# A change to a kernel

A Trainium2 kernel in raw Bass. Each change is traced through the code before it is run; then its result is given, and at the end why.

## The inputs

From the reference program:

~~~python
D_MODEL = 2048
BATCH = 1
SEQ = 256
DEPTH = 1
GMLP_WIDTH = 1024
GMLP_GROUPS = 8
GMLP_GROUP_DIM = GMLP_WIDTH // GMLP_GROUPS
CHUNK = 128
ATTN_HEADS = 8
HEAD_DIM = 128
ATTN_WIDTH = ATTN_HEADS * HEAD_DIM
Q_LORA_RANK = 512
IDX_HEADS = 16
IDX_HEAD_DIM = 64
IDX_ROPE_DIM = 32
INDEX_TOPK = 256
QUERY_BLOCK = 128
ROPE_THETA = 10000.0
FFN_HIDDEN = -(-8 * D_MODEL // (3 * 256)) * 256
N_MOD = 6
NORM_EPS = 1e-6
COL_UV = 0
COL_QLAT = COL_UV + 2 * GMLP_WIDTH
COL_K = COL_QLAT + Q_LORA_RANK
COL_V = COL_K + ATTN_WIDTH
COL_KIDX = COL_V + ATTN_WIDTH
COL_IDXW = COL_KIDX + IDX_HEAD_DIM
COL_GATE = COL_IDXW + IDX_HEADS
IN_COLS = COL_GATE + 2 * D_MODEL
DEPTH_2 = 2
N_A_LAYERS = DEPTH_2 // 2
N_B_LAYERS = DEPTH_2 - N_A_LAYERS
RMS_EPS = 1e-6
E_A = D_MODEL
POOL_WINDOWS = (2, 4, 8, 16)
N_POOL_GROUPS = len(POOL_WINDOWS)
POOL_GROUP_DIM = E_A // N_POOL_GROUPS
HEADS_PER_GROUP = D_MODEL // HEAD_DIM
DILATED_PAIRS = ((128, 1), (512, 4), (2048, 16))
NEG_INF = -1e30
def setup_inputs(seed=0):
    out = dict(first_inputs(seed))
    for name, value in second_inputs(seed + 1).items():
        if name != "x":
            out[name + "_2"] = value
    return out
def setup_inputs(seed=0):
    import zlib
    import numpy as np
    out = dict(_drawn_inputs(seed))
    spreads = {}
    factors = {'gmlp_ln_b': 8.0, 'kidx_ln_b': 5.438, 'norm_kv_2': 3.58, 'norm_b_2': 3.432}
    for name, (base, spread) in spreads.items():
        noise = np.random.default_rng([zlib.crc32(name.encode()), seed]).standard_normal(out[name].shape)
        drawn = base * np.exp(spread * noise) if base else spread * noise
        out[name] = __import__('jax').numpy.asarray(drawn.astype(out[name].dtype))
    for name, factor in factors.items():
        out[name] = (out[name] * factor).astype(out[name].dtype)
    return out
~~~

## The kernel

This version passes the check below. Parts that the changes do not touch are left out, as marked.

~~~python
from contextlib import ExitStack, contextmanager
import numpy as np
import concourse.bass as bass
from concourse import mybir
F32 = mybir.dt.float32
F32R = mybir.dt.float32r
BF16 = mybir.dt.bfloat16
ALU = mybir.AluOpType
ACT = mybir.ActivationFunctionType
AX_X = mybir.AxisListType.X
P = 128
TT = 2
T = TT * P
D = 2048
KD = D // P
N = 512
UNIT = 1024
RING = 4
GW = 1024
HEADS1, HEADS2, HD = 8, 16, 128
# ... lines 21 to 26 left out
NG = 3
# ... lines 28 to 44 left out
Q_HEADS = 4
Q_TILES = HEADS2 // Q_HEADS * NG
# ... lines 47 to 53 left out
HALF_TILES = KD // 2
# ... lines 55 to 81 left out
START_SLOTS, LATE_SLOTS = 6, 4
# ... lines 83 to 85 left out
LATE_SUMS = [LATE[b * KD + KD - 1] + 3 * half for b in range(LATE_WIDE) for half in range(2)]
# ... lines 87 to 94 left out
TILES_BEFORE_OUT_A = TILES_BEFORE_DOWN + 4 + 8
TILES_BEFORE_OUT_B = TILES_BEFORE_OUT_A + 4 + 8 + Q_TILES + 4
TURNED_BEFORE_FFN = 2 + KD // 2 + 2 * 4
KX_COPIED = KD // 2 + 1
# ... lines 99 to 111 stand in the diff
    def at(self, name, div=1):
        n = self.n.get(name, 0) // div
        step = self.steps.get(name, 0)
        if self.turn is None or not step:
            return n
        assert step % div == 0
        return self.turn * (step // div) + n
    def up(self, name, k=1, div=1):
        self.n[name] = self.n.get(name, 0) + k
        return self.at(name, div)
# ... lines 122 to 125 left out
    def loop(self, engine, turns, **steps):
        first = dict(self.n)
        self.steps = steps
        with engine.Fori(0, turns) as turn:
            self.turn = turn
            yield turn
        self.turn, self.steps = None, {}
        done = {k: v - first.get(k, 0) for k, v in self.n.items() if v != first.get(k, 0)}
        assert done == steps, (done, steps)
        for k, s in steps.items():
            self.n[k] = first.get(k, 0) + turns * s
def two_blocks(nc, x_in, fm_in, row_in, table_in, mask1_in, mask2_in, pool_in, ws_in, kidx_in,
               wa, wb, wc, out):
    with ExitStack() as ctx:
        def sem(name):
            return ctx.enter_context(nc.semaphore(name))
        top = [nc.sbuf_base + 127 & ~127]
        def sb(name, shape, dt=F32, at=None):
            size = int(np.prod(shape[1:])) * (2 if dt == BF16 else 4)
            if at is None:
                at = top[0] + 31 & ~31
                top[0] = at + size
            return nc.alloc_sbuf_tensor_at(name, shape, dt, offset=at)
        raw = sb("raw", [P, RING, UNIT])
# ... lines 150 to 154 left out
        tok = sb("tok", [P, 2, TT, N])
# ... lines 156 to 162 left out
        ropeC = sb("ropeC", [P, TT, HD])
        ropeS = sb("ropeS", [P, TT, HD])
# ... lines 165 to 180 left out
        h_at = top[0]
        Hh = sb("Hh", [P, KD, T], F32R)
        Hl = sb("Hl", [P, KD, T], F32R)
        free = top[0]
        KB = 1024
# ... lines 186 to 231 left out
        late_raw = [sb(f"late_raw{i}", [P, UNIT], at=at) for i, at in enumerate(
            (q_at, q_at + 4 * KB, x_at, x_at + 8 * KB))]
        hidh = sb("hidh", [P, FK, T], F32R, at=free)
        hidl = sb("hidl", [P, FK, T], F32R, at=free + FK * T * 4)
        macc_end = sb("macc_end", [P, UNIT], at=free + 2 * FK * T * 4)
        fmix = sb("fmix", [P, TT, D], at=h_at)
        gm2 = sb("gm2", [P, D], at=h_at + 16 * KB)
        zh = sb("zh", [P, KD, T], F32R, at=free)
        zl = sb("zl", [P, KD, T], F32R, at=free + 16 * KB)
        hbh = sb("hbh", [P, KD, T], F32R, at=free + 32 * KB)
        hbl = sb("hbl", [P, KD, T], F32R, at=free + 48 * KB)
        top[0] = free + 64 * KB
        u = sb("u", [P, TT, N])
        ph = sb("ph", [P, 4, T], F32R)
        pl = sb("pl", [P, 4, T], F32R)
# ... lines 247 to 253 stand in the diff
        top[0] = free + 64 * KB
# ... lines 255 to 261 stand in the diff
            end1, top[0], free + 2 * FK * T * 4 + UNIT * 4, nc.sbuf_usable_end)
        acc = ctx.enter_context(nc.psum_tensor("acc", [P, 4, N], F32))
        tb = ctx.enter_context(nc.psum_tensor("tb", [P, 4, N], F32))
# ... lines 265 to 285 left out
        acc_free = [sem(f"acc_free{i}") for i in range(4)]
        tb_free = [sem(f"tb_free{i}") for i in range(4)]
        tok_ready = sem("tok_ready")
# ... lines 289 to 294 stand in the diff
        hid_split = sem("hid_split")
        u_turned = sem("u_turned")
        u_taken = sem("u_taken")
# ... lines 298 to 321 left out
        s_ready = sem("s_ready")
# ... lines 323 to 361 left out
        blocks_out = sgt[:].rearrange("p a (j m) -> p (a j) m", j=2)
# ... lines 363 to 367 left out
        def _(sp):
            sp.dma_start(fm[:], fm_in).then_inc(fm_loaded, 16)
            c = Counts()
            def load(src):
# ... lines 372 to 377 left out
                sp.dma_start(raw[:, s, 0:src.shape[-1]], src).then_inc(raw_loaded[s], 16)
# ... lines 379 to 426 left out
        def _(pool):
# ... lines 428 to 454 left out
            for n in range(FT):
                pool.wait_ge(hid_blocks, n + 1)
                for i in range(4):
# ... lines 458 to 463 stand in the diff
            def split(units, n_wide=UNIT):
                for _ in range(units):
                    n = 4 * 80 if c.n.get("unit", 0) in NARROW else n_wide
                    c.up("raw", MODS.get(c.n.get("unit", 0), 0))
                    r, s = c.slot("raw", RING), c.slot("unit", RING)
                    act.wait_ge(raw_loaded[r], c.at("raw", RING) * 16 + 16)
                    c.up("raw")
                    act.wait_ge(unit_used, c.at("unit") + 1)
                    act.activation(hi[:, s, 0:n], raw[:, r, 0:n], ACT.Copy).then_inc(hi_ready, 1)
                    c.up("unit")
            def split_to(unit, n=UNIT):
                split(unit - c.n.get("unit", 0), n)
# ... lines 476 to 493 left out
            def copy_tile(dst, k):
                for b in range(2):
                    act.wait_ge(tr_copy, c.up("copy"))
                    act.activation(dst[:, cols(k + 2 * b, 2), :], tb[:, b, :].rearrange("p (k t) -> p k t", k=2),
                                   ACT.Copy).then_inc(tb_free[b], 1)
            def read_out(dst_of, pair, func=ACT.Copy, scaled=False):
                for tt in range(TT):
                    ins = act.activation(dst_of(tt), acc[:, 2 * pair + tt, :], func,
                                         scale=rstd[:, tt:tt + 1] if scaled else 1.0)
                    ins.then_inc(acc_free[2 * pair + tt], 1)
# ... lines 504 to 517 left out
            def store_gate(i):
                act.wait_ge(row_ready, c.up("row"))
                act.activation(gate_row[:], tb[0:KD, 2, 0:P], ACT.Copy).then_inc(row_copied, 1)
                act.wait_ge(row_copied, i + 1)
                act.sem_inc(tb_free[2], 1)
# ... lines 523 to 535 left out
            def put_by(part):
                finished(4 if part == 0 else 2 + 2 * part + 1)
                for tt in range(TT):
                    b = 2 * (part % 2) + tt
                    act.activation(part_at(part, tt), acc[:, b, :], ACT.Copy).then_inc(acc_free[b], 1)
# ... lines 541 to 543 left out
            def scale_first():
# ... lines 545 to 548 left out
                act.activation(Hh[:, 0:2, :], xnT[:, 0:2, :], ACT.Copy).then_inc(in_hi, 1)
# ... lines 550 to 554 left out
            def scale_in(q):
# ... lines 556 to 560 left out
                act.activation(Hh[:, 4 * q:4 * q + 4, :], xnT[:, 4 * q:4 * q + 4, :], ACT.Copy).then_inc(in_hi, 1)
# ... lines 562 to 570 left out
            for n in (slice(0, D // 2), slice(D // 2, D)):
                for tt in range(TT):
                    act.activation(xn[:, tt, n], x[:, tt, n], ACT.Copy, scale=rstd[:, tt:tt + 1]).then_inc(start_normed, 1)
            for k in range(KD // 2):
                act.wait_ge(tr_copy, c.up("copy"))
                act.activation(xnT[:, 2 * k:2 * k + 2, :], tb[:, k % 3, :].rearrange("p (k t) -> p k t", k=2), ACT.Copy)\
                    .then_inc(tb_free[k % 3], 1)
            for b in range(3):
                act.wait_ge(tb_free[b], 1 + len(range(b, KD // 2, 3)))
# ... lines 580 to 613 left out
            act.activation(kxT[0:80, :], tb[0:80, 2, 0:T], ACT.Copy).then_inc(tb_free[2], 1)
            split_to(K3B)
            act.wait_ge(tr_copy, c.up("copy"))
            act.activation(kx[:], tb[:, 2, 0:TT * 80].rearrange("p (t n) -> p t n", t=TT), ACT.Copy).then_inc(tb_free[2], 1)
# ... lines 618 to 633 left out
            act.wait_ge(tr_copy, c.up("copy"))
            act.activation(kT2[0:64, 0, :], tb[0:64, 2, 0:T], ACT.Copy)
            act.activation(kT2[64:128, 1, :], tb[64:128, 2, 0:T], ACT.Copy).then_inc(tb_free[2], 1)
# ... lines 637 to 658 left out
            for upto in range(GATES0 + 10, MERGE0 + 6):
# ... lines 660 to 669 left out
                if since_turn == 0 and 0 <= turn_of < HEADS1:
                    act.wait_ge(tr_copy, c.up("copy"))
                    act.activation(pt1[:], tb[:, 1, 0:384], ACT.Copy).then_inc(tb_free[1], 1)
# ... lines 673 to 709 left out
            act.wait_ge(half_done, c.up("half"))
# ... lines 711 to 749 left out
            def hidden_hi(n, turned):
                act.wait_ge(hid_turned, turned)
                for tt in range(TT):
                    act.activation(hidh[:, cols(n * 4, 4), tt * P:(tt + 1) * P].rearrange("p k (i t) -> p k i t", i=4),
                                   turned_half(tt), ACT.Copy).then_inc(hid_hi, 1)
# ... lines 755 to 780 left out
            for tt in range(TT):
                if tt == 0:
                    act.wait_ge(half_done, c.up("half"))
# ... lines 784 to 800 left out
            for kt in range(2):
                act.wait_ge(tr_split, c.up("split"))
                act.activation(Hh[:, kt, :], tb[:, kt, 0:T], ACT.Copy, scale=vec("norm_a", kt)).then_inc(first_normed, 1)
# ... lines 804 to 836 left out
            with c.loop(act, 2, unit=16, raw=16, split=4, acc0=1, acc1=1) as i:
                for e in range(2):
                    split(7)
                    n = c.up(f"acc{e}")
                    for tt in range(TT):
                        act.wait_ge(acc_free[2 * e + tt], n + 1)
                        act.activation(x[:, tt, cols((i * 2 + e) * N, N)], tok[:, e, tt, :], ACT.Copy)
                        ins = act.activation(junk[:, tt, :], tok[:, e, tt, :], ACT.Square, accum_out=ssqp[:, tt, cols(i * 2 + e, 1)])
# ... lines 845 to 849 left out
                        take_hi(hbh, k, b, lambda j: vec("norm_b", k + j))
                        if b == 0:
                            split(1)
# ... lines 853 to 873 stand in the diff
                    act.wait_ge(att_ready, c.up("att"))
                    ins = act.activation(att2[:, at], att2[:, at], ACT.Exp, bias=nmax[:, tt:tt + 1],
                                         accum_out=esum[:, tt:tt + 1])
                ins.then_inc(exp_ready, 1)
            def take_keys(head):
                split_to(SCORES_AT[head] + 3 + 4)
                act.wait_ge(tr_copy, c.up("copy"))
                act.activation(pt2[:], tb[:, 3, 0:384], ACT.Copy).then_inc(tb_free[3], 1)
            def gate(i):
# ... lines 883 to 922 stand in the diff
            gate(3)
            take_hi_tile(Hh, 12)
            act.wait_ge(s_ready, HEADS1 + HEADS2)
            act.wait_ge(s_ready, HEADS1 + HEADS2)
            for i in range(2):
                act.dma_start(nf[:, i * GW:(i + 1) * GW], row_in[2 + i].partition_broadcast(P)).then_inc(row_loaded, 16)
            c.n["acc0"] = c.n["acc1"] = TILES_BEFORE_OUT_B // 2
# ... lines 930 to 953 left out
        def _(dve):
            c = Counts()
            def chain(ins):
                ins.then_inc(dve_chain, 1)
                dve.wait_ge(dve_chain, c.up("chain"))
            def split(units, n_wide=UNIT):
                for _ in range(units):
                    n = 4 * 80 if c.n.get("unit", 0) in NARROW else n_wide
                    if c.n.get("unit", 0) in TAKES:
                        add_up_block()
                    for q, kt in START_AT.get(c.n.get("unit", 0), ()):
                        start_unit(q, kt)
                    if c.n.get("unit", 0) in LATE:
                        late_unit(LATE.index(c.n["unit"]))
                    r, s = c.slot("raw", RING), c.slot("unit", RING)
                    dve.wait_ge(hi_ready, c.up("unit"))
                    dve.tensor_tensor(lo[:, s, 0:n], raw[:, r, 0:n], hi[:, s, 0:n].bitcast(F32), ALU.subtract)\
                        .then_inc(unit_split, 1)
                    c.up("raw")
            def split_to(unit, n=UNIT):
                split(unit - c.n.get("unit", 0), n)
            def tile_done(ahead=RING):
                dve.wait_ge(unit_used, c.at("unit") + (RING - ahead))
            def late_unit(i):
# ... lines 978 to 992 left out
                else:
                    s = c.slot("raw", RING)
                    dve.wait_ge(raw_loaded[s], c.at("raw", RING) * 16 + 16)
# ... lines 996 to 1013 left out
            def gated_gain(gate, gain):
                dve.tensor_tensor(fG[:], modfm[:, gate:gate + KD], vec(gain, 0, KD), ALU.mult).then_inc(gate_ready, 1)
# ... lines 1016 to 1026 left out
            def base_of(tt):
                chain(dve.tensor_reduce(ssq[:, tt], ssqp[:, tt, 0:3], AX_X, ALU.add))
# ... lines 1029 to 1031 left out
            def sum_squares(parts=4):
                chain(dve.tensor_reduce(ssq[:], ssqp[:, :, 0:parts], AX_X, ALU.add))
            def layer_norm_stats(src, chunks):
                for tt in range(TT):
                    for i, chunk in enumerate(chunks):
                        ins = dve.bn_stats(stats[:, tt, i, :], src(tt, chunk))
                chain(ins)
                for tt in range(TT):
                    ins = dve.bn_aggr(mv[:, tt, :], stats[:, tt, 0:len(chunks), :])
                chain(ins)
# ... lines 1042 to 1048 stand in the diff
                for tt in range(TT):
                    at, tmp, o = h4(src(tt) if src else acc[:, 2 * pair + tt, 0:width]), h4(sgt[:, tt, 0:width]), h4(dst(tt))
                    ins = dve.tensor_tensor(tmp[:, :, 0:half], at[:, :, half:rot], spread(sin[:, tt, 0:half]), ALU.mult)
                    if tt == 1:
                        chain(ins)
                    dve.tensor_tensor(tmp[:, :, half:rot], at[:, :, 0:half], spread(sin[:, tt, half:rot]), ALU.mult)
                    ins = dve.tensor_tensor(o[:, :, 0:rot], at[:, :, 0:rot], spread(cos[:, tt, 0:rot]), ALU.mult)
                    if rot < dim:
                        ins = dve.tensor_copy(o[:, :, rot:dim], at[:, :, rot:dim])
                    if src is None:
                        ins.then_inc(acc_free[2 * pair + tt], 1)
                for tt in range(TT):
                    tmp, o = h4(sgt[:, tt, 0:width]), h4(dst(tt))
# ... lines 1062 to 1068 stand in the diff
                                            src_hi[:, cols(k, 2), :].bitcast(F32), ALU.subtract)
                else:
                    for j in range(2):
                        ins = dve.scalar_tensor_tensor(dst[:, cols(k + j, 1), :], tb[:, b:b + 1, j * T:(j + 1) * T], gain(j),
                                                       src_hi[:, cols(k + j, 1), :].bitcast(F32), ALU.mult, ALU.subtract)
                if last:
                    ins.then_inc(tb_free[b], 1)
            def take_lo_tile(dst, src_hi, k, gain=None, banks=(0, 1)):
                for i, b in enumerate(banks):
                    dve.wait_ge(tr_hi, c.up("hi"))
                    take_lo(dst, src_hi, k + 2 * i, b, gain and (lambda j, i=i: gain(2 * i + j)))
            def masked_scores(att, parts, tokens):
                for dst, scores, mask, free in parts:
                    ins = dve.scalar_tensor_tensor(dst, scores, SCALE, mask, ALU.mult, ALU.add)
                    if free is not None:
                        ins.then_inc(free, 1)
# ... lines 1085 to 1105 left out
            def start_rows(m):
                half, s = m // HALF_TILES, m % START_SLOTS
# ... lines 1108 to 1129 left out
            def start_base(i):
                pair = pair_of(i)
                dve.wait_ge(mod_summed, i + 1)
                dve.tensor_tensor(pair(modfm[:, 0:8]), pair(tb[:, 3, BASE_COLS:BASE_COLS + 8]), pair(vec("b_mod", 0, 8)), ALU.add)                    .then_inc(mod_based, 1)
            def start_pair_input(i):
                k = 2 * i
                pair = pair_of(i)
# ... lines 1137 to 1165 left out
            for b in range(3):
                dve.wait_ge(tb_free[b], 1 + len(range(b, KD // 2, 3)))
# ... lines 1168 to 1176 left out
            dve.tensor_tensor(Hl[:, 0:2, :], xnT[:, 0:2, :], Hh[:, 0:2, :].bitcast(F32), ALU.subtract).then_inc(in_split, 1)
# ... lines 1178 to 1180 left out
            def add_part(q, part, pair, last):
                dve.wait_ge(unit_used, RING + last + 1)
                for tt in range(TT):
                    dve.wait_ge(acc_free[2 * (part % 2) + tt], part // 2 + 2)
                    dve.tensor_tensor(part_at(part, tt), acc[:, 2 * pair + tt, :], part_at(part, tt), ALU.add)                        .then_inc(acc_free[2 * pair + tt], 1)
# ... lines 1186 to 1203 left out
            for tt in range(TT):
                dve.tensor_scalar(tok[:, 0, tt, :], tb[:, tt, :], rstd[:, tt:tt + 1], None, ALU.mult)\
                    .then_inc(tb_free[tt], 1)
# ... lines 1207 to 1216 left out
            dve.wait_ge(tb_free[2], 1 + len(range(2, KD // 2, 3)) + 2)
# ... lines 1218 to 1226 left out
            def turn_query(t):
                split_to(QI3 + 4 * t + 5)
                tile_done(3)
                dve.wait_ge(tr_copy, TOK_TURNED[t])
                dve.wait_ge(tok_ready, t + 2)
# ... lines 1232 to 1236 left out
            def add_uv(part):
# ... lines 1238 to 1240 left out
                dve.sem_inc(uv_summed, 1)
# ... lines 1242 to 1245 left out
            keys = (slice(T, T + P), slice(0, T))
# ... lines 1247 to 1277 left out
            def gate_u(first):
                for g in range(first, first + 4):
# ... lines 1280 to 1285 left out
                    if g % 2 == 1:
                        ins.then_inc(tb_free[b], 1)
# ... lines 1288 to 1310 left out
            def attended(head):
                dve.wait_ge(o_ready, c.up("o"))
                for tt in range(TT):
                    ins = dve.tensor_scalar(O1[:, tt, cols(head * HD, HD)], tb[:, 2, tt * P:(tt + 1) * P],
                                            resum[:, tt:tt + 1], None, ALU.mult)
                ins.then_inc(tb_free[2], 1)
            for head in range(HEADS1 + 1):
                if head < HEADS1:
                    split_to(HEAD_AT[head] + 5)
                    dve.wait_ge(tr_copy, COPIES_BEFORE_K2 - HEADS1 + head)
                    dve.wait_ge(s_ready, c.up("s"))
# ... lines 1322 to 1340 left out
            def merge_b(j):
# ... lines 1342 to 1349 left out
                ins.then_inc(tok_ready, 1)
# ... lines 1351 to 1361 left out
            def gated_tile(dst, gains, pair, col):
                dve.wait_ge(gate_loaded, 16 if gains is gm1 else 32)
                for tt in range(TT):
                    dve.wait_ge(evac, c.up("evac"))
                    dve.tensor_tensor(dst[:, tt, cols(col, N)], acc[:, 2 * pair + tt, :], gains[:, cols(col, N)], ALU.mult)\
                        .then_inc(acc_free[2 * pair + tt], 1)
# ... lines 1368 to 1417 left out
            split_x(0).then_inc(tb_free[0], 1)
            dve.sem_inc(tb_free[1], 1)
            split(1)
            for k in range(1, KD // 2):
# ... lines 1422 to 1425 left out
                split_x(k).then_inc(tb_free[(k + 1) % 4], 1)
# ... lines 1427 to 1435 left out
            def hidden(units=6):
                split(units)
                tile_done(2)
                for tt in range(TT):
                    dve.tensor_tensor(tok[:, 0, tt, :], acc[:, 2 + tt, :], sgt[:, tt, :], ALU.mult).then_inc(acc_free[2 + tt], 1)
# ... lines 1441 to 1450 stand in the diff
                hidden_lo(n - 1, TT * (n - 1))
                hidden()
            add_bias(GATE_F, KD)
            gated_gain(GATE_F, "g_post_ffn")
            with c.loop(dve, FT - FFN_MOD, unit=16, raw=16, hidden=1) as n:
# ... lines 1456 to 1484 left out
            for kt in range(2):
                dve.wait_ge(first_normed, kt + 1)
                dve.scalar_tensor_tensor(Hl[:, kt, :], tb[:, kt, 0:T], vec("norm_a", kt), Hh[:, kt, :].bitcast(F32),
                                         ALU.mult, ALU.subtract).then_inc(tb_free[kt], 1)
# ... lines 1489 to 1501 left out
            def pooled_group(g, first=8):
# ... lines 1503 to 1508 left out
                for b in range(2):
                    dve.sem_inc(tb_free[2 + b], 1)
# ... lines 1511 to 1530 left out
                for tt in range(TT):
                    dve.tensor_tensor(tok[:, 1, tt, :], tb[:, 2 + tt, :], sgt[:, tt, :], ALU.mult).then_inc(tb_free[2 + tt], 1)
# ... lines 1533 to 1537 left out
            with c.loop(dve, 2, unit=16, raw=16, hi=4) as i:
                for e in range(2):
# ... lines 1540 to 1545 left out
                    for b in range(2):
                        k = t * 4 + 2 * b
                        dve.wait_ge(tr_hi, c.up("hi"))
                        take_lo(Hl, Hh, k, b, lambda j: vec("norm_kv", k + j), last=False)
# ... lines 1550 to 1553 left out
            dve.wait_ge(evac, c.up("evac", 4))
            sum_squares()
            rms(D)
            for table in (ropeC, ropeS):
# ... lines 1558 to 1578 stand in the diff
                by_group = lambda ap: ap.rearrange("p (g t) -> p g t", t=P)
                masked_scores(att2, (
                    (att2[:, 0:2 * T], tb[:, 0, :], mask2[:, 0:2, :].rearrange("p g t -> p (g t)"), tb_free[0]),
                    (att2[:, 2 * T:S1], tb[:, 1, 0:T], mask2[:, 2, :], tb_free[1]),
                    (att2[:, S1:S1 + P], tb[:, 2, 0:P], mask2[:, 0, P:T], None),
                    (by_group(att2[:, S1 + P:]), by_group(tb[:, 2, P:NG * P]), mask2[:, 1:, P:T], tb_free[2])),
                    ((1, slice(0, S1)), (0, slice(S1, S1 + NG * P))))
                dve.wait_ge(exp_ready, c.up("exp"))
                dve.reciprocal(resum[:], esum[:])
                for g in range(1, NG):
                    for at, w in ((0, T), (S1, P)):
                        ins = dve.tensor_tensor(att2[:, at:at + w], att2[:, at:at + w], att2[:, at + g * w:at + (g + 1) * w],
                                                ALU.add)
                        if g == 1 and at:
                            chain(ins)
                ins.then_inc(p_ready, 1)
            def attended(head):
                split_to(SCORES_AT[head] + 4 + 4)
                dve.wait_ge(o_ready, c.up("o"))
                for tt in range(TT):
                    ins = dve.tensor_scalar(O2[:, tt, cols(head * HD, HD)], tb[:, 2, tt * P:(tt + 1) * P], resum[:, tt:tt + 1],
                                            None, ALU.mult)
                ins.then_inc(tb_free[2], 1)
            def gated(i):
                split_to(GATE_B + 8 * i + 12)
                for tt in range(TT):
                    dve.wait_ge(acc_free[2 * (i % 2) + tt], (TILES_BEFORE_OUT_B - 4 + i) // 2 + 2)
                    ins = dve.tensor_tensor(tok[:, 0, tt, :], O2[:, tt, i * N:(i + 1) * N], sgt[:, tt, :], ALU.mult)
                ins.then_inc(tok_ready, 1)
# ... lines 1608 to 1644 stand in the diff
            take_lo_tile(Hl, Hh, 12)
            for i in range(3):
                split(8)
                tile_done()
# ... lines 1649 to 1660 left out
            for tt in range(TT):
                if tt == 0:
                    dve.wait_ge(half_done, c.up("half"))
# ... lines 1664 to 1672 left out
        def _(pe):
            c = Counts()
            pe.sem_inc(unit_used, RING)
            pe.sem_inc(mod_read, 2)
            pe.sem_inc(hi_ready, FIRST_UNITS)
            pe.sem_inc(unit_split, FIRST_UNITS)
            for b in range(4):
                pe.sem_inc(acc_free[b], 1)
                pe.sem_inc(tb_free[b], 1)
# ... lines 1682 to 1692 left out
            def open_tile(pair, n=N):
                for tt in range(TT):
                    pe.wait_ge(acc_free[2 * pair + tt], c.at(f"acc{pair}") + 1)
                c.up(f"acc{pair}")
                return lambda tt: acc[:, 2 * pair + tt, 0:n]
            def unit(dst, h, l, k, kts, n, first, last, between=None):
# ... lines 1699 to 1701 left out
                pe.wait_ge(unit_split, c.at("raw"))
# ... lines 1703 to 1705 left out
            def tile(h, l, pair, units, n=N, kts=2, k=0, dst=None, before={}, after={}, between=None):
                if dst is None:
                    dst = open_tile(pair, n)
                for i in range(units):
                    if i in before:
                        before[i]()
                    unit(dst, h, l, k + kts * i, kts, n, i == 0, i == units - 1, between if i == 0 else None)
                    if i in after:
                        after[i]()
# ... lines 1715 to 1739 left out
            def read_out(pair):
                for tt in range(TT):
                    pe.wait_ge(acc_free[2 * pair + tt], c.at(f"acc{pair}") + 1)
            def taken(*banks):
                for b in banks:
                    pe.wait_ge(tb_free[b], c.at(f"tb{b}") + 1)
# ... lines 1746 to 1748 left out
            def transpose_pair(src, b, done):
# ... lines 1750 to 1753 left out
                ins.then_inc(done, 1)
# ... lines 1755 to 1757 left out
            def transpose_tok(slot, done):
                transpose_tile(lambda tt: tok[:, slot, tt, :], done)
            def turned(slot, done=tr_copy):
                pe.wait_ge(tok_ready, c.up("tok"))
                transpose_tok(slot, done)
# ... lines 1763 to 1788 left out
            def sum_rows(m):
                half, s = m // HALF_TILES, m % START_SLOTS
# ... lines 1791 to 1797 left out
            def sum_half(half):
                pe.wait_ge(mod_used, start_used((half + 1) * HALF_TILES))
# ... lines 1800 to 1819 left out
            def index_unit(q):
# ... lines 1821 to 1823 left out
                pe.wait_ge(unit_split, c.at("raw"))
# ... lines 1825 to 1877 left out
            def index_weights():
# ... lines 1879 to 1881 left out
                ins.then_inc(tr_copy, 1)
# ... lines 1883 to 1885 left out
            def index_keys():
# ... lines 1887 to 1890 left out
                ins.then_inc(tr_copy, 1)
# ... lines 1892 to 1936 left out
            def scores(head):
                fill(0)
                pe.matmul(tb[:, 0, 0:T], qT[:, head, P:T], kT[:, head, :], start=True, stop=True)
                pe.matmul(tb[:, 0, T:T + P], qT[:, head, 0:P], kT[:, head, 0:P], start=True, stop=True)\
                    .then_inc(s_ready, 1)
            def key_major(head):
# ... lines 1943 to 1946 left out
                ins.then_inc(tr_copy, 1)
            def output(head):
# ... lines 1949 to 1953 left out
                pe.matmul(tb[:, 2, HD:2 * HD], pt1[:, P:T], vh(1), start=False, stop=True).then_inc(o_ready, 1)
# ... lines 1955 to 1971 left out
            def turn_y(k):
                if k < 4:
                    src = lambda tt, j: z[:, tt, GW + (2 * k + j) * P:GW + (2 * k + j + 1) * P]
                else:
                    if k % 2 == 0:
                        taken(2)
                    src = lambda tt, j: O1[:, tt, (2 * k - 8 + j) * P:(2 * k - 7 + j) * P]
# ... lines 1979 to 2020 left out
            tile(Hh, Hl, 0, 8, before={k: (lambda k=k: pe.wait_ge(*split_by[k])) for k in range(KD // 2)},
                 after={k: (lambda k=k: turn_x(k + 3)) for k in range(KD // 2 - 3)})
# ... lines 2023 to 2027 left out
            for t in range(4):
                if t == 0:
                    tile(hidh, hidl, 0, FK // 2, before={i: (lambda n=n: pe.wait_ge(hid_split, n)) for i, n in ((0, FT - 1), (FK // 2 - 2, FT))},
                         after={1: lambda: gate_rows_out(1)})
# ... lines 2032 to 2069 left out
            pooling_group(0, before={k: (lambda k=k: pe.wait_ge(*split_by[k])) for k in range(KD // 2)},
                          after={k: (lambda k=k: turn_x3(k + 3)) for k in range(KD // 2 - 3)},
                          between=lambda: pe.wait_ge(*second_x3))
            with c.loop(pe, 3, unit=20, raw=20, acc0=1, acc1=1, tb0=1, tb1=1, tb2=2, tb3=2) as g:
                pooling_group(g + 1, after={1: last_group})
            with c.loop(pe, 2, unit=16, raw=16, acc0=1, acc1=1, tb0=2, tb1=2):
                for e in range(2):
# ... lines 2077 to 2079 left out
                        transpose_tok(1 - e, tr_split)
                    tile(zh, zl, e, 8, before={6: split_now}, after={1: last_tile})
            def last_out():
# ... lines 2083 to 2105 stand in the diff
                fill(3)
                S1 = NG * T
                for i, at in enumerate((0, P, S1)):
                    ins = pe.transpose(tb[:, 3, i * P:(i + 1) * P], att2[:, at:at + P], ident[:])
                ins.then_inc(tr_copy, 1)
            def output(head):
                taken(3)
                fill(2)
                vh = lambda tt: v2[:, tt, head * HD:(head + 1) * HD]
                pe.matmul(tb[:, 2, 0:HD], pt2[:, T:T + P], vh(0), start=True, stop=True)
                pe.matmul(tb[:, 2, HD:2 * HD], pt2[:, 0:P], vh(0), start=True, stop=False)
                pe.matmul(tb[:, 2, HD:2 * HD], pt2[:, P:T], vh(1), start=False, stop=True).then_inc(o_ready, 1)
            def attention_after(unit):
                for head in range(HEADS2):
                    if unit == SCORES_AT[head] + 3:
# ... lines 2121 to 2129 stand in the diff
                if unit in GATE_TURNED_AT:
                    turned(0, tr_split)
            for t in range(Q_TILES + 4):
                tile(hbh, hbl, t % 2, 8, after={i: (lambda u=QB + 8 * t + i: attention_after(u)) for i in range(8)})
            for t in range(4):
                if t == 0:
                    tile(Hh, Hl, 0, 8, before={6: split_now}, after={1: lambda: turned(0, tr_split)})
                elif t < 3:
                    tile(Hh, Hl, t % 2, 8)
                else:
                    tile_by_halves(Hh, Hl, 1, 8)
# ... lines 2141 to 2145 left out
def _rope(dim):
    inv = 1.0 / (np.float32(10000.0) ** (np.arange(0, dim, 2, dtype=np.float32) / np.float32(dim)))
    ang = np.arange(T, dtype=np.float32)[:, None] * inv[None, :].astype(np.float32)
    cos, sin = np.cos(ang), np.sin(ang)
# ... lines 2150 to 2159 left out
def _layout(a):
# ... lines 2161 to 2181 left out
    keys, values, us, vs = (at_k, at_k + N), (at_v, at_v + N), (0, N), (GW, GW + N)
# ... lines 2183 to 2208 left out
    stream, at, first = [wmod[0:RING_MODS], wa[0:min(MODS)]], RING_MODS, min(MODS)
    for unit in sorted(MODS):
        stream += [wa[first:unit], wmod[at:at + 1]]
        at, first = at + 1, unit
# ... lines 2213 to 2233 left out
~~~

## The check

Each version is built for the chip and then run in the instruction-level simulator with its race detector on. The run must end, and the outputs must be finite and agree with the reference within bounds. A version can fail by a data race, a semaphore race, a deadlock, NaN or inf, wrong values, a read of memory that it has not written, or a refusal by the build. The simulator fills memory that was never written with NaN and refuses most reads of bytes that still belong to an earlier tile.

## Change 1, to the kernel above

~~~diff
--- before.py
+++ after.py
@@ -99,13 +99,10 @@
 TOK_TURNED = KX_COPIED + 2, KX_COPIED + 4, KX_COPIED + 7, KX_COPIED + 9
 COPIES_BEFORE_K2 = TOK_TURNED[3] + 4 + HEADS1
 QB = A_UNITS
-QUERIES_AT = {n: QB + 24 * (n // 3) + (13, 19, 27)[n % 3] for n in range(Q_TILES)}
-SCORES_AT = {h: QB + 24 * (h // Q_HEADS + 1) + 5 + 6 * (h % Q_HEADS) for h in range(HEADS2)}
+SCORES_AT = {h: QB + 24 * (h // Q_HEADS + 1) + 9 + 6 * (h % Q_HEADS) for h in range(HEADS2)}
 GATE_B = QB + B_UNITS
-GATE_TURNED_AT = [GATE_B + 13, GATE_B + 19, GATE_B + 27]
-def copies_with(n):
-    b, g = divmod(n, NG)
-    return COPIES_BEFORE_K2 + 8 + 2 * (n + 1) + (0 if b == 0 else 4 * (b - 1) + 1 + g + (g == 2))
+GATE_TURNED_AT = [GATE_B + 12, GATE_B + 18, GATE_B + 30]
+MOVED = 16 * 16
 class Counts:
     def __init__(self):
         self.n, self.turn, self.steps = {}, None, {}
@@ -247,7 +244,7 @@
         uT = sb("uT", [P, 4, T])
         inverses = sb("inverses", [P, max(WINDOWS)])
         sums = [u[:].rearrange("p a (b t) -> p (a b) t", b=2), tok[:, 0].rearrange("p a (b t) -> p (a b) t", b=2)]
-        k2T = sb("k2T", [P, HEADS2, T], at=free)
+        k2T = sb("k2T", [P, HEADS2 // Q_HEADS, 4, TT * P], at=free)
         v2 = sb("v2", [P, TT, D], at=free + 16 * KB)
         nf = sb("nf", [P, D], at=free)
         xg = sb("xg", [P, TT, 3 * N], at=free + 16 * KB)
@@ -255,7 +252,7 @@
         O2 = sb("O2", [P, TT, D])
         top[0] = max(top[0], free + 64 * KB + 4 * KB + 8 * KB + 6 * KB)
         mask2 = sb("mask2", [P, NG, T])
-        qT2 = [sb(f"qT2_{i}", [P, Q_HEADS * NG, T], at=h_at + i * 20 * KB) for i in range(2)]
+        qT2 = [sb(f"qT2_{i}", [P, NG, 4, TT * P], at=h_at + i * 20 * KB) for i in range(2)]
         att2 = sb("att2", [P, NG * 384])
         pt2 = sb("pt2", [P, 384], at=tok_at + TT * N * 4)
         assert max(end1, top[0], free + 2 * FK * T * 4 + UNIT * 4) <= nc.sbuf_usable_end, (
@@ -289,6 +286,12 @@
         tr_split = sem("tr_split")
         tr_hi = sem("tr_hi")
         tr_copy = sem("tr_copy")
+        keys_rotated = sem("keys_rotated")
+        key_blocks = sem("key_blocks")
+        keys_moved = sem("keys_moved")
+        queries_rotated = sem("queries_rotated")
+        query_blocks = sem("query_blocks")
+        queries_moved = sem("queries_moved")
         hid_blocks = sem("hid_blocks")
         hid_turned = sem("hid_turned")
         hid_hi = sem("hid_hi")
@@ -458,6 +461,21 @@
                     for j in range(4):
                         pool.dma_start(blocks_in[32 * j:32 * j + 32, i, :], blocks_out[32 * i:32 * i + 32, j, :])\
                             .then_inc(hid_turned, 16)
+            for n in range(HEADS2 // Q_HEADS):
+                pool.wait_ge(key_blocks, n + 1)
+                for i in range(4):
+                    for j in range(4):
+                        pool.dma_start(k2T[32 * j:32 * j + 32, n, i, :], blocks_out[32 * i:32 * i + 32, j, :])\
+                            .then_inc(keys_moved, 16)
+            for n in range(Q_TILES):
+                b, g = divmod(n, NG)
+                if b > 1 and g == 0:
+                    pool.wait_ge(s_ready, HEADS1 + Q_HEADS * (b - 1))
+                pool.wait_ge(query_blocks, n + 1)
+                for i in range(4):
+                    for j in range(4):
+                        pool.dma_start(qT2[b % 2][32 * j:32 * j + 32, g, i, :], blocks_out[32 * i:32 * i + 32, j, :])\
+                            .then_inc(queries_moved, 16)
         @block.scalar
         def _(act):
             c = Counts()
@@ -853,21 +871,11 @@
             split(1)
             root()
             act.wait_ge(rstd_ready, c.at("var"))
-            with c.loop(act, 4, unit=16, raw=16, copy=2) as i:
-                split(6)
-                copy_tile(k2T, i * 4)
-                split(8)
+            with c.loop(act, 4, unit=16, raw=16) as i:
+                split(14)
                 tile_done()
                 read_out(lambda tt: v2[:, tt, cols(i * N, N)], 1, scaled=True)
                 split(2)
-            def take_queries(n):
-                b, g = divmod(n, NG)
-                split_to(QUERIES_AT[n] + 5)
-                for bank in range(2):
-                    act.wait_ge(tr_copy, c.up("copy"))
-                    k = 2 * bank * NG + g
-                    act.activation(qT2[b % 2][:, k:k + NG + 1:NG, :], tb[:, bank, :].rearrange("p (k t) -> p k t", k=2), ACT.Copy)\
-                        .then_inc(tb_free[bank], 1)
             def exponents(head):
                 split_to(SCORES_AT[head] + 5)
                 for tt, at in ((1, slice(0, NG * T)), (0, slice(NG * T, NG * (T + P)))):
@@ -883,40 +891,30 @@
                 split_to(GATE_B + 8 * i + 12)
                 tile_done()
                 read_out(lambda tt: sgt[:, tt, :], i % 2, ACT.Silu, scaled=True)
-            for b in range(HEADS2 // Q_HEADS + 1):
+            for b in range(1, HEADS2 // Q_HEADS + 1):
                 head = Q_HEADS * (b - 1)
                 if b > 1:
+                    take_keys(head - 2)
+                    exponents(head - 1)
                     take_keys(head - 1)
-                if b > 0:
-                    take_queries(3 * b - 1)
-                    exponents(head)
                 if b == 4:
+                    act.wait_ge(queries_moved, MOVED * Q_TILES)
                     gate(0)
-                if b > 0:
-                    take_keys(head)
-                    exponents(head + 1)
-                if b < 4:
-                    take_queries(3 * b)
-                else:
+                exponents(head)
+                take_keys(head)
+                if b == 4:
                     split_to(GATE_TURNED_AT[0] + 4)
                     take_hi_tile(Hh, 0)
-                if b > 0:
-                    take_keys(head + 1)
+                    gate(1)
+                exponents(head + 1)
+                take_keys(head + 1)
                 if b == 4:
-                    gate(1)
-                if b > 0:
-                    exponents(head + 2)
-                if b < 4:
-                    take_queries(3 * b + 1)
-                else:
                     split_to(GATE_TURNED_AT[1] + 4)
                     take_hi_tile(Hh, 4)
-                if b > 0:
-                    take_keys(head + 2)
-                if b == 4:
-                    gate(2)
-                if b > 0:
-                    exponents(head + 3)
+                exponents(head + 2)
+            take_keys(HEADS2 - 2)
+            gate(2)
+            exponents(HEADS2 - 1)
             take_keys(HEADS2 - 1)
             split_to(GATE_TURNED_AT[2] + 4)
             take_hi_tile(Hh, 8)
@@ -1042,7 +1040,7 @@
                 dve.tensor_scalar(var[:], mv[:, :, 1:2].rearrange("p t a -> p (t a)"), EPS, None, ALU.add)\
                     .then_inc(var_ready, 1)
                 inverse_root()
-            def rotate(pair, dst, heads, dim, half, cos, sin, width=N, src=None):
+            def rotate(pair, dst, heads, dim, half, cos, sin, width=N, src=None, done=tok_ready):
                 h4 = lambda ap: ap.rearrange("p (h d) -> p h d", h=heads)
                 spread = lambda ap: ap.unsqueeze(1).to_broadcast([P, heads, ap.shape[-1]])
                 rot = 2 * half
@@ -1062,7 +1060,15 @@
                     ins = dve.tensor_tensor(o[:, :, 0:rot], o[:, :, 0:rot], tmp[:, :, 0:rot], ALU.add)
                     if tt == 0:
                         chain(ins)
-                ins.then_inc(tok_ready, 1)
+                ins.then_inc(done, 1)
+            def turn_blocks(out_of, done):
+                for tt in range(TT):
+                    ins = dve.transpose(out_of(tt), tok[:, 0, tt, :].rearrange("p (k j c) -> p j k c", k=4, j=4))
+                ins.then_inc(done, 1)
+            def head_major(tt):
+                return blocks_out[:, :, tt * P:(tt + 1) * P].rearrange("p j (k t) -> p j k t", k=4)
+            def head_minor(tt):
+                return blocks_out.rearrange("p j (t s k) -> p j s k t", s=TT, k=4)[:, :, tt]
             def take_lo(dst, src_hi, k, b, gain=None, last=True):
                 if gain is None:
                     ins = dve.tensor_tensor(dst[:, cols(k, 2), :], tb[:, b, :].rearrange("p (k t) -> p k t", k=2),
@@ -1441,10 +1447,7 @@
                 n = c.up("hidden")
                 for tt in range(TT):
                     dve.wait_ge(acc_free[2 + tt], n + (TILES_BEFORE_OUT // 2 + 3))
-                for tt in range(TT):
-                    ins = dve.transpose(blocks_out[:, :, tt * P:(tt + 1) * P].rearrange("p j (k t) -> p j k t", k=4),
-                                        tok[:, 0, tt, :].rearrange("p (k j c) -> p j k c", k=4, j=4))
-                ins.then_inc(hid_blocks, 1)
+                turn_blocks(head_major, hid_blocks)
                 split(10)
             hidden(FFN0 + 18 - c.n["unit"])
             for n in range(1, FFN_MOD):
@@ -1558,21 +1561,26 @@
                 for tt in range(TT):
                     ins = dve.tensor_scalar(table[:, tt, :], table[:, tt, :], rstd[:, tt:tt + 1], None, ALU.mult)
             chain(ins)
-            c.n["copy"] = COPIES_BEFORE_K2
-            with c.loop(dve, 4, unit=16, raw=16, copy=2, chain=2):
+            with c.loop(dve, 4, unit=16, raw=16, chain=2) as n:
                 split(5)
                 tile_done(3)
-                dve.wait_ge(tr_copy, c.at("copy"))
-                c.up("copy", 2)
-                rotate(0, lambda tt: tok[:, 0, tt, :], 4, HD, HD // 2, ropeC, ropeS)
-                split(11)
+                rotate(0, lambda tt: tok[:, 0, tt, :], 4, HD, HD // 2, ropeC, ropeS, done=keys_rotated)
+                split(1)
+                dve.wait_ge(keys_rotated, n + 1)
+                turn_blocks(head_minor, key_blocks)
+                split(10)
+                dve.wait_ge(keys_moved, n * MOVED + MOVED)
             dve.wait_ge(mask_loaded, 16)
             S1 = NG * T
             def turn_queries(n):
                 split_to(QB + 8 * n + 11)
                 dve.wait_ge(unit_used, RING + QB + 8 * n + 8)
-                dve.wait_ge(tr_copy, copies_with(n - 1) if n else COPIES_BEFORE_K2 + 8)
-                rotate(n % 2, lambda tt: tok[:, 0, tt, :], 4, HD, HD // 2, ropeC, ropeS)
+                if n > 0:
+                    dve.wait_ge(queries_moved, MOVED * n)
+                rotate(n % 2, lambda tt: tok[:, 0, tt, :], 4, HD, HD // 2, ropeC, ropeS, done=queries_rotated)
+                split(1)
+                dve.wait_ge(queries_rotated, n + 1)
+                turn_blocks(head_minor, query_blocks)
             def softmax(head):
                 split_to(SCORES_AT[head] + 5)
                 dve.wait_ge(s_ready, c.up("s"))
@@ -1608,37 +1616,36 @@
             def gated_lo(i):
                 split_to(GATE_TURNED_AT[i] + 5)
                 take_lo_tile(Hl, Hh, 4 * i)
-            for b in range(HEADS2 // Q_HEADS + 1):
+            turn_queries(0)
+            turn_queries(1)
+            for b in range(1, HEADS2 // Q_HEADS + 1):
                 head = Q_HEADS * (b - 1)
-                if b > 0:
-                    turn_queries(3 * b - 1)
+                turn_queries(3 * b - 1)
                 if b > 1:
+                    attended(head - 2)
+                    softmax(head - 1)
                     attended(head - 1)
-                if b > 0:
-                    softmax(head)
                 if b < 4:
                     turn_queries(3 * b)
                 else:
+                    dve.wait_ge(query_blocks, Q_TILES)
                     gated(0)
-                if b > 0:
-                    attended(head)
+                softmax(head)
+                attended(head)
+                if b < 4:
                     softmax(head + 1)
-                if b == 4:
+                    turn_queries(3 * b + 1)
+                    attended(head + 1)
+                else:
                     gated_lo(0)
-                if b > 0:
+                    gated(1)
+                    softmax(head + 1)
                     attended(head + 1)
-                if b < 4:
-                    turn_queries(3 * b + 1)
-                else:
-                    gated(1)
-                if b > 0:
-                    softmax(head + 2)
-                if b == 4:
                     gated_lo(1)
-                if b > 0:
-                    attended(head + 2)
-                    softmax(head + 3)
+                softmax(head + 2)
             gated(2)
+            attended(HEADS2 - 2)
+            softmax(HEADS2 - 1)
             attended(HEADS2 - 1)
             gated_lo(2)
             gated(3)
@@ -2083,23 +2090,26 @@
                 read_out(1)
                 transpose_tok(1, tr_split)
             tile(Hh, Hl, 0, 8, before={6: split_now}, after={1: last_out})
-            tile(Hh, Hl, 1, 8, after={1: lambda: turned(0)})
-            with c.loop(pe, 3, unit=16, raw=16, acc0=1, acc1=1, tb0=1, tb1=1, tok=1):
+            tile(Hh, Hl, 1, 8)
+            with c.loop(pe, 3, unit=16, raw=16, acc0=1, acc1=1):
                 tile(Hh, Hl, 0, 8)
-                tile(Hh, Hl, 1, 8, after={1: lambda: turned(0)})
-            def turned_queries(n):
-                pe.wait_ge(tok_ready, c.up("tok"))
-                transpose_tok(0, tr_copy)
+                tile(Hh, Hl, 1, 8)
             def scores(head):
-                q = lambda g, at, n: qT2[head // Q_HEADS % 2][:, head % Q_HEADS * NG + g, at:at + n]
-                k = lambda n: k2T[:, head, 0:n]
+                b, at = head // Q_HEADS, head % Q_HEADS
+                if head == 0:
+                    pe.wait_ge(keys_moved, MOVED * (HEADS2 // Q_HEADS))
+                if head % Q_HEADS == 0:
+                    pe.wait_ge(queries_moved, MOVED * NG * (b + 1))
+                by_token = lambda ap: ap.rearrange("p i (t s k) -> p s k (i t)", s=TT, k=Q_HEADS)[:, :, at]
+                queries, keys = [by_token(qT2[b % 2][:, g]) for g in range(NG)], by_token(k2T[:, b])
                 fill(0)
                 fill(1)
                 for g in range(NG):
-                    pe.matmul(tb[:, g // 2, (g % 2) * T:(g % 2 + 1) * T], q(g, P, P), k(T), start=True, stop=True)
+                    pe.matmul(tb[:, g // 2, (g % 2) * T:(g % 2 + 1) * T].rearrange("p (s t) -> p s t", s=TT), queries[g][:, 1], keys,
+                              start=True, stop=True)
                 fill(2)
                 for g in range(NG):
-                    ins = pe.matmul(tb[:, 2, g * P:(g + 1) * P], q(g, 0, P), k(P), start=True, stop=True)
+                    ins = pe.matmul(tb[:, 2, g * P:(g + 1) * P], queries[g][:, 0], keys[:, 0], start=True, stop=True)
                 ins.then_inc(s_ready, 1)
             def key_major(head):
                 pe.wait_ge(p_ready, c.up("p"))
@@ -2121,9 +2131,6 @@
                         key_major(head)
                     if unit == SCORES_AT[head] + 4:
                         output(head)
-                for n in range(Q_TILES):
-                    if unit == QUERIES_AT[n]:
-                        turned_queries(n)
                 for head in range(HEADS2):
                     if unit == SCORES_AT[head]:
                         scores(head)
~~~

### Trace

1. The hunks in order.
 - Constants: QUERIES_AT and `copies_with` go. SCORES_AT moves +5 to +9. GATE_TURNED_AT becomes GATE_B+12, +18, +30. MOVED = 256.
 - k2T becomes [P,4,4,256] at `free`. qT2 becomes two [P,NG,4,256] at `h_at + i * 20 * KB`.
 - Six new semaphores.
 - Pool: 4 key blocks and 12 query blocks, 16 DMAs each, from `blocks_out` (sgt).
 - Scalar: `copy_tile` and `take_queries` go; the head order is new; a queries_moved wait precedes gate(0).
 - Vector: `rotate(done=)`, `turn_blocks`, `head_major`/`head_minor`; the key loop, `turn_queries` and the head order change.
 - PE: the K and Q transposes go; `scores` reads strided operands.

2. Sizes. k2T is 4·4·256·4 = 16 KiB, as HEADS2·T·4 was. qT2 is 3·4·256·4 = 12 KiB, as 12·256·4 was. No growth.

3. Is the layout right? `head_minor` splits 256 as (t=32, s=2, k=4). The 32×32 transposes put token 32i+t, dim 32j+c of head k at partition 32i+c, block j, offset 8t+4s+k. The DMA `[32*i:32*i+32, j, :]` -> `[32*j:32*j+32, n, i, :]` gives dim 32j+c, index i, (t s k). `by_token` merges (i t): i steps 256 and t steps 8 over 32, so it is one step of 8 over 128 tokens, and s steps 4. keys is [P,2,128] and queries[g][:,1] is [P,128]. The score columns come out as s·128+token, as before. The Vector transpose works within 32×32 blocks, as the Trainium skill's Vector page says, and the DMAs supply the crossing. The DMA takes partitions through dim 0 on both sides. The layout holds.

4. Key loop. Vector splits 5+1+10 = 16 units, and `rotate` chains twice, matching chain=2. `rotate` uses sgt as scratch and `turn_blocks` overwrites sgt. `dve.wait_ge(keys_rotated, n + 1)` puts the write after the last scratch read. Turn 0 waits keys_moved 256 and turn 3 waits 1024, so the next scratch write follows the DMA reads. PE drops tb0, tb1 and tok from its loop steps, and Scalar drops its copies; the producing increments go with them, so the counters agree.

5. Query hand-over. n=0 follows keys_moved 1024. n=1 waits 256 and n=11 waits 2816, before touching sgt or tok slot 0. Pool at n=6 (b=2, g=0) waits s_ready 8+4 = 12, so heads 0–3 have finished reading qT2[0] before it is refilled; at n=9 it waits 16. `scores(0)` waits keys_moved 1024 and queries_moved 768. Scalar waits queries_moved 3072 before gate(0) writes sgt. Vector waits query_blocks 12 before gated(0) writes tok. These close.

6. Can the engines deadlock? Units relative to QB: scores at 33, 39, 45, 51, 57, … 105, 111, 117, 123; key_major is +3 and output +4. Tile t at unit 8t needs pair t−2 freed.
 - First trips: `turn_queries(2)` reaches count 28 and (3) reaches 36; softmax(0) needs 38, whose last unit 37 needs unit 33 used, which precedes scores(0).
 - Then softmax(1) stands at 44, so `split_to(43)` in `turn_queries(4)` does nothing. Its `split(1)` takes unit 44, needing unit 40 used; tile 5 opens there with pair 1 freed by query 3. It runs.
 - Middle: `turn_queries(6)` precedes softmax(4) and frees pair 0 before unit 64.
 - Last: gated(0) ends at count 108, then softmax(12) goes to 110. PE after 108 runs key_major(12), then `turned`, and both have their producers. No cycle appears in the printed lines.

7. sgt between gates: Scalar runs gate(0), take_hi_tile(Hh, 0), gate(1), take_hi_tile(Hh, 4), gate(2). Each take_hi needs the transpose of tok that gated(i) wrote, so gated(i) has read sgt before gate(i+1) writes it.

8. The aliasing of qT2 with Hh and Hl is next, since both sit at `h_at`. T = 256 makes each k row 1 KiB and Hh 16 KiB, so Hl[:, k] starts at h_at + 16 + k KiB. qT2[1] covers h_at + 20 to 32 KiB, which is Hl[:, 4:16]. Heads 12–15 have b=3, so they read qT2[1].

9. Which bytes does each head own? The old index was `head % Q_HEADS * NG + g`: head 12 at 20–23 KiB, 13 at 23–26, 14 at 26–29, 15 at 29–32. The new index is `[:, g, i, (t s k)]`: g=0 at 20–24 KiB, g=1 at 24–28, g=2 at 28–32, with all four heads interleaved word by word. Thus every head needs the g=0 plane until scores(15).

10. When is 20–24 KiB overwritten? `gated_lo(1)` calls `take_lo_tile(Hl, Hh, 4)`, writing Hl[:, 4:6] from bank 0 and Hl[:, 6:8] from bank 1: exactly the g=0 plane. gated_lo(0) writes 16–20 KiB, which is clear. The Vector order at b=4 is:
 `attended(head + 1)`, `gated_lo(1)`, `softmax(head + 2)`.
 So gated_lo(1) precedes softmax(14). PE transposes its tile after unit 114; scores(14) is after 117 and scores(15) after 123.

11. Does anything delay gated_lo(1) until scores(15) is done? The opposite holds. key_major(14), after unit 120, waits p_ready, which softmax(14) raises after gated_lo(1) on the same queue. PE reaches scores(15) only afterwards. Its `queries[0]` then reads residues of the gated attention output in place of head 15's g=0 queries, for both token tiles. No later query DMA refills qT2[1].

12. scores(14) too? The tile transposed after 114 uses banks 0 and 1, freed by `ins.then_inc(tb_free[b], 1)` in take_lo. `fill(0)` and `fill(1)` precede the first score matmul. The body of `fill` is left out; if it waits on tb_free, head 14 also reads the overwritten plane in a fixed order. If it does not, the two accesses would be unordered. Head 15's ordering does not rest on this.

13. The remaining cases. gated_lo(2) writes 24–28 KiB; its transpose is after unit 126, past scores(15), so it is safe. take_hi writes Hh within 0–16 KiB, touching only qT2[0], whose last reader is scores(11), before the transpose after unit 108. Scores(12) and (13), after 105 and 111, come before the transpose after 114, so those heads read good data, and that read is ordered with the write through tr_split and tr_hi.

14. Weighing. The certain fault is the overwrite of the g=0 query plane: head 15 always, head 14 very probably. The write and head 15's read are ordered by p_ready, so a race report is not the natural outcome there. The replaced words are finite, written float32 residues, so neither NaN nor an unwritten read is expected. One of three key/query groups for one or two of sixteen heads gets wrong scores, and the softmax carries that into the output projection. The run should end with finite but wrong outputs. A race at scores(14) is the second possibility.

Verdict before the run: it gives wrong values (chance of passing: 6 in 100).

### Result

The version read memory that it had not written, or went out of bounds.

~~~text
RuntimeError: Attempt to read data for sbuf tensor qT2_1_148 (id: 105) accessed memory that's potentially conflicting with
  - Hl_80 (line 145, 
~~~

## Trying a fix

Steps 9 to 11 found this fault. The message's qT2_1_148 is qT2[1], whose g=0 plane holds the bytes of Hl[:, 4:8], and Hl_80 is Hl, written there by gated_lo(1). The message is cut after "line 145,". Plane g=0 needs bytes untouched until scores(15).

~~~diff
--- before.py
+++ after.py
@@ -253,5 +253,6 @@
         top[0] = max(top[0], free + 64 * KB + 4 * KB + 8 * KB + 6 * KB)
         mask2 = sb("mask2", [P, NG, T])
-        qT2 = [sb(f"qT2_{i}", [P, NG, 4, TT * P], at=h_at + i * 20 * KB) for i in range(2)]
+        qT2 = [[sb(f"qT2_{i}_{g}", [P, 4, TT * P], at=h_at + at * KB) for g, at in enumerate(planes)]
+               for i, planes in enumerate(((0, 4, 20), (8, 24, 28)))]
         att2 = sb("att2", [P, NG * 384])
         pt2 = sb("pt2", [P, 384], at=tok_at + TT * N * 4)
@@ -475,5 +476,5 @@
                 for i in range(4):
                     for j in range(4):
-                        pool.dma_start(qT2[b % 2][32 * j:32 * j + 32, g, i, :], blocks_out[32 * i:32 * i + 32, j, :])\
+                        pool.dma_start(qT2[b % 2][g][32 * j:32 * j + 32, i, :], blocks_out[32 * i:32 * i + 32, j, :])\
                             .then_inc(queries_moved, 16)
         @block.scalar
@@ -2102,5 +2103,5 @@
                     pe.wait_ge(queries_moved, MOVED * NG * (b + 1))
                 by_token = lambda ap: ap.rearrange("p i (t s k) -> p s k (i t)", s=TT, k=Q_HEADS)[:, :, at]
-                queries, keys = [by_token(qT2[b % 2][:, g]) for g in range(NG)], by_token(k2T[:, b])
+                queries, keys = [by_token(qT2[b % 2][g][:]) for g in range(NG)], by_token(k2T[:, b])
                 fill(0)
                 fill(1)
~~~

The last four heads now read planes at 8, 24 and 28 KiB, first overwritten by tiles transposed after unit 126, while scores(15) follows unit 123. The plane at 20 KiB moves to qT2[0], last read by scores(11), before gated_lo(1). The two sets cover the same 24 KiB as before, so no space is added and no wait changes. The remaining risk is a second fault in the new hand-over that the stopped run hid. Chance of passing: 85 in 100.

The patched version failed with a data race.

~~~text
RaceCondition: Single-core race (core 0)
READ(O2_145) without proper synchronization with prior op WRITE(O2_145) which is DVE instruction #1974, but this READ is only synchronized with DVE instructions through #1970.
Prior Instruction I-9004 : DVE TensorScalarPtr wait:S[o_ready]>=24 out=[dt.float32@O2_145_set+1920:[[4096, 128], [1, 128]]] in=[dt.float32@tb_set+1024:[[2048, 128], [1, 128]], dt.float32@resum_76_set:[[2, 128], [1, 1]]] op0=AluOpType.mult reverse0=False op1=AluOpType.bypass reverse1=False apply_transpose=False is_tensor_scalar_addr=False is_scalar_tensor_tensor=False is_tensor_tensor_scan=False negate_second_output=False 
Current Instruction I-9013 : DVE TensorTensor wait:S[acc_free2]>=60 out=[dt.float32@tok_53_set:[[2048, 128], [1, 512]]] in=[dt.float32@O2_145_set+1536:[[4096, 128], [1, 512]], dt.float32@sgt_78_set:[[1024, 128], [1, 512]]] op=AluOpType.mult 
~~~

### A second try, on top of the first

The first fault is gone; another that it hid now shows. The write at O2_145 offset 1920 is attended(15), the read at 1536 is gated(3): both on DVE, and queue order alone makes no such read safe. SCORES_AT[15] moved from QB+119 to QB+123, so attended(15) now stands after split unit QB+130 instead of QB+126. gated(3) takes unit QB+131, whose hi_ready rests on unit QB+127 being used, thus on that unit's unit_split. Formerly attended(15) preceded that split; now it follows, so the synchronization reaches #1970 and misses #1974. The acc_free2 wait also covers only the gate tile ending at QB+127. Both halves of attended(15) need a completion wait before gated(3). Chaining the second covers both, and tb_free[2] is raised afterwards. Earlier heads are covered by later units.

~~~diff
--- before.py
+++ after.py
@@ -1608,5 +1608,9 @@
                     ins = dve.tensor_scalar(O2[:, tt, cols(head * HD, HD)], tb[:, 2, tt * P:(tt + 1) * P], resum[:, tt:tt + 1],
                                             None, ALU.mult)
-                ins.then_inc(tb_free[2], 1)
+                if head == HEADS2 - 1:
+                    chain(ins)
+                    dve.sem_inc(tb_free[2], 1)
+                else:
+                    ins.then_inc(tb_free[2], 1)
             def gated(i):
                 split_to(GATE_B + 8 * i + 12)
~~~

The chain increment fires when the second tensor_scalar of head 15 completes, and Vector waits for it before gated_lo(2) and gated(3), so both O2 halves are covered. The bank is still released once, after its reads finished. The chain adds one count outside any loop, so no loop assertion moves, and waiting on its own completed work cannot deadlock. A further ordering lost in the tail by the later heads is the remaining risk. Chance of passing: 85 in 100.

The patched version passed the check.

The pass confirms both mends together. The first was also run alone: it removed the refused read and left the race. The second was run only on top of the first, and the patched version was not run on a chip. One detail of the second try needs correcting. The `acc_free2` wait covers more than the gate tile: Scalar runs `take_keys(HEADS2 - 1)` before `gate(3)`, and its `tr_copy` follows the `p_ready` of `softmax(15)`. The splits of QB+128 to QB+130 stand between that softmax and `attended(15)`, so #1970 fits the last add of `softmax(15)` rather than the split of QB+127. The write #1974 comes after it and stays uncovered. The patch cures the overwrite and supplies the missing completion wait, with the DMA hand-over and strided scores kept. Vector now stands still after its last `attended` until the write completes. The `chain` increment could be waited for later, just before `gated(3)`, with `gated_lo(2)` running in between.

## Why change 1 failed

The rule comes from the check's text: the simulator "refuses most reads of bytes that still belong to an earlier tile". Before the change, `head % Q_HEADS * NG + g` left only head 12 and the first plane of head 13 below 24 KiB, and both had been read by then.

By the code's addresses and order, a chip would score head 15 with wrong queries (not run).

The second fault has its own rule. The Trainium skill's VectorE page says that the flush between two Vector instructions does not make a read after a write safe. The read needs a wait that rests on the write's completion. The earlier score position gave one by way of `unit_split`, PE and `hi_ready`. The page's measurements show no stale read once one Vector instruction stands between, as the split of unit QB+131 and `gated_lo(2)` do here, so this race need not show as wrong numbers on a chip.

The trace in hindsight. Steps 8 to 11 hold and decide the first fault. Step 14 went wrong: "neither NaN nor an unwritten read is expected" and "The run should end with finite but wrong outputs". It assumed that the simulator lets a stale read through and leaves the fault to the comparison of values. Two named tensors lie over one address, with the later write through one name and the later read through the other, so the read is refused before the outputs are compared.

Step 12's head 14 depends on the unprinted `fill`, but it belongs to the same fault, and the patched version removes it with the same relocation.

Step 6 followed the new positions for deadlock and step 7 followed sgt, but no step followed O2 from the last `attended` to `gated(3)`. The move of SCORES_AT by four units took away that ordering, and only the first patched run showed it.

To carry over. When a change re-orders the axes of a buffer that aliases another tensor, recompute which bytes the last reader still needs when the alias is written. If the later read goes through the first tensor's name, expect this simulator to refuse the read rather than to report wrong values. When a change moves work along a pipeline, also recount which semaphore wait used to cover each write and its read on the same engine.
